# Context phase: when the helper PSUM tiles start using the third "mx3" bank

A Trainium2 kernel in Tile, reviewed for correctness before it was run.

## The reference

~~~python
import jax, jax.numpy as jnp
from jax import lax
import numpy as np
D_MODEL = 2048
BATCH = 1
SEQ = 1024
DEPTH = 1
GRID_W = 64
CTX_LEN = 256
D_INNER = D_MODEL
W_A = D_INNER // 2
W_B = D_INNER - W_A
HG_HEADS = 8
HG_DK = W_A // HG_HEADS
HG_DV = W_A // HG_HEADS
ML_HEADS = 4
ML_DH = W_B // ML_HEADS
CHUNK = 64
CONV_K = 3
N_IN = 5 * W_A + 5 * W_B + 4 * ML_HEADS
ALPHA = (2 * DEPTH) ** 0.25
BETA = (8 * DEPTH) ** -0.25
LN_EPS = 1e-5
NORM_EPS = 1e-6
kernel_name = "hymba_hgrn2_mlstm_bidir_dit_block"
def layer_norm(a, g, b):
    af = a.astype(jnp.float32)
    mu = jnp.mean(af, axis=-1, keepdims=True)
    var = jnp.mean(jnp.square(af - mu), axis=-1, keepdims=True)
    out = (af - mu) * lax.rsqrt(var + LN_EPS) * g.astype(jnp.float32) + b.astype(jnp.float32)
    return out.astype(a.dtype)
def modulate(a, shift, scale):
    af = a.astype(jnp.float32)
    mu = jnp.mean(af, axis=-1, keepdims=True)
    var = jnp.mean(jnp.square(af - mu), axis=-1, keepdims=True)
    n = (af - mu) * lax.rsqrt(var + LN_EPS)
    return (n * (1.0 + scale.astype(jnp.float32)) + shift.astype(jnp.float32)).astype(a.dtype)
def rms_norm(a):
    return a * lax.rsqrt(jnp.mean(jnp.square(a), axis=-1, keepdims=True) + NORM_EPS)
def head_layer_norm(a):
    mu = jnp.mean(a, axis=-1, keepdims=True)
    var = jnp.mean(jnp.square(a - mu), axis=-1, keepdims=True)
    return (a - mu) * lax.rsqrt(var + NORM_EPS)
def heads(a, n_heads):
    return a.reshape(a.shape[:2] + (n_heads, a.shape[-1] // n_heads))
def flip(a):
    return jnp.flip(a, axis=1)
def to_chunks(a):
    bsz, t = a.shape[:2]
    a = a.reshape((bsz, t // CHUNK, CHUNK) + a.shape[2:])
    return jnp.swapaxes(jnp.moveaxis(a, 1, 0), 2, 3)
def from_chunks(o):
    o = jnp.moveaxis(jnp.swapaxes(o, 2, 3), 0, 1)
    return o.reshape((o.shape[0], o.shape[1] * o.shape[2]) + o.shape[3:])
def hgrn2_scan(q, k, v, logf, s0):
    mask = jnp.tril(jnp.ones((CHUNK, CHUNK), dtype=bool))[:, :, None]
    def step(s, inp):
        qc, kc, vc, gc = inp
        b = jnp.cumsum(gc, axis=2)
        o_inter = jnp.einsum('bhtk,bhkv->bhtv', qc * jnp.exp(b), s)
        diff = b[:, :, :, None, :] - b[:, :, None, :, :]
        decay = jnp.exp(jnp.where(mask, diff, -jnp.inf))
        scores = jnp.einsum('bhtk,bhsk,bhtsk->bhts', qc, kc, decay)
        o = o_inter + jnp.einsum('bhts,bhsv->bhtv', scores, vc)
        b_last = b[:, :, -1]
        k_dec = kc * jnp.exp(b_last[:, :, None, :] - b)
        s_new = jnp.exp(b_last)[..., None] * s + jnp.einsum('bhsk,bhsv->bhkv', k_dec, vc)
        return s_new, o
    s_fin, o = lax.scan(step, s0, (to_chunks(q), to_chunks(k), to_chunks(v), to_chunks(logf)))
    return from_chunks(o), s_fin
def mlstm_scan(q, k, v, log_i, log_f, state):
    mask = jnp.tril(jnp.ones((CHUNK, CHUNK), dtype=bool))
    def step(carry, inp):
        c_mat, n_vec, m = carry
        qc, kc, vc, ic, fc = inp
        b = jnp.cumsum(fc, axis=-1)
        log_w = jnp.where(mask, b[..., :, None] - b[..., None, :] + ic[..., None, :], -jnp.inf)
        m_inter = b + m[..., None]
        m_t = jnp.maximum(m_inter, jnp.max(log_w, axis=-1))
        w_inter = jnp.exp(m_inter - m_t)
        w_qk = jnp.exp(log_w - m_t[..., None]) * jnp.einsum('bhtk,bhsk->bhts', qc, kc)
        num = (w_inter[..., None] * jnp.einsum('bhvk,bhtk->bhtv', c_mat, qc)
               + jnp.einsum('bhts,bhsv->bhtv', w_qk, vc))
        den = w_inter * jnp.einsum('bhk,bhtk->bht', n_vec, qc) + jnp.sum(w_qk, axis=-1)
        h = num / jnp.maximum(jnp.abs(den), jnp.exp(-m_t))[..., None]
        m_new = m_t[..., -1]
        w_s = jnp.exp(b[..., -1:] - b + ic - m_new[..., None])
        decay = jnp.exp(b[..., -1] + m - m_new)
        c_new = decay[..., None, None] * c_mat + jnp.einsum('bhsv,bhsk->bhvk', w_s[..., None] * vc, kc)
        n_new = decay[..., None] * n_vec + jnp.einsum('bhs,bhsk->bhk', w_s, kc)
        return (c_new, n_new, m_new), h
    st, h = lax.scan(step, state, (to_chunks(q), to_chunks(k), to_chunks(v), to_chunks(log_i), to_chunks(log_f)))
    return from_chunks(h), st
def short_conv(a, w, b, grid):
    ch = a.shape[-1]
    w = w.astype(jnp.float32)
    if grid:
        rows = a.shape[1] // GRID_W
        img = a.reshape(a.shape[0], rows, GRID_W, ch)
        out = lax.conv_general_dilated(img, w[:, :, None, :], (1, 1), 'SAME',
                                       dimension_numbers=('NHWC', 'HWIO', 'NHWC'), feature_group_count=ch)
        out = out.reshape(a.shape)
    else:
        out = lax.conv_general_dilated(a, w[1][:, None, :], (1,), 'SAME',
                                       dimension_numbers=('NWC', 'WIO', 'NWC'), feature_group_count=ch)
    return jax.nn.silu(out + b.astype(jnp.float32))
def hgrn2_gates(z, lb):
    f = lb + (1.0 - lb) * jax.nn.sigmoid(z)
    return jnp.log(f), 1.0 - f
def zero_states(bsz):
    hg = jnp.zeros((bsz, HG_HEADS, HG_DK, HG_DV), jnp.float32)
    ml = (jnp.zeros((bsz, ML_HEADS, ML_DH, ML_DH), jnp.float32),
          jnp.zeros((bsz, ML_HEADS, ML_DH), jnp.float32),
          jnp.zeros((bsz, ML_HEADS), jnp.float32))
    return (hg, hg, ml, ml)
def mix(u, grid, states, lb, conv_w_l, conv_b_l, gate_b_l, hg_norm_l, ml_norm_l):
    u = u.astype(jnp.float32)
    bsz, t = u.shape[:2]
    splits = [W_A, 2 * W_A, 3 * W_A, 4 * W_A, 5 * W_A,
              5 * W_A + 2 * W_B, 5 * W_A + 3 * W_B, 5 * W_A + 4 * W_B, 5 * W_A + 5 * W_B]
    a_q, a_ff, a_fb, a_i, a_z, b_qk, b_v, b_o, b_z, b_g = jnp.split(u, splits, axis=-1)
    hg_f0, hg_b0, ml_f0, ml_b0 = states
    q_a = heads(jax.nn.silu(a_q), HG_HEADS)
    v_a = heads(a_i, HG_HEADS)
    logf_f, k_f = hgrn2_gates(a_ff, lb[0])
    logf_b, k_b = hgrn2_gates(a_fb, lb[1])
    o_f, hg_f = hgrn2_scan(q_a, heads(k_f, HG_HEADS), v_a, heads(logf_f, HG_HEADS), hg_f0)
    o_b, hg_b = hgrn2_scan(flip(q_a), flip(heads(k_b, HG_HEADS)), flip(v_a), flip(heads(logf_b, HG_HEADS)), hg_b0)
    o_a = rms_norm(o_f + flip(o_b)) * hg_norm_l.astype(jnp.float32).reshape(HG_HEADS, HG_DV)
    y_a = o_a.reshape(bsz, t, W_A) * jax.nn.silu(a_z)
    qk = short_conv(b_qk, conv_w_l, conv_b_l, grid)
    q_m, k_m = jnp.split(qk, 2, axis=-1)
    q_m = heads(q_m, ML_HEADS)
    k_m = heads(k_m, ML_HEADS) * (ML_DH ** -0.5)
    v_m = heads(b_v, ML_HEADS)
    g = b_g.reshape(bsz, t, 4, ML_HEADS) + gate_b_l.astype(jnp.float32)
    log_i_f, log_i_b = g[:, :, 0], g[:, :, 1]
    log_f_f, log_f_b = jax.nn.log_sigmoid(g[:, :, 2]), jax.nn.log_sigmoid(g[:, :, 3])
    h_f, ml_f = mlstm_scan(q_m, k_m, v_m, log_i_f, log_f_f, ml_f0)
    h_b, ml_b = mlstm_scan(flip(q_m), flip(k_m), flip(v_m), flip(log_i_b), flip(log_f_b), ml_b0)
    h = head_layer_norm(h_f + flip(h_b)) * ml_norm_l.astype(jnp.float32).reshape(ML_HEADS, ML_DH)
    y_b = h.reshape(bsz, t, W_B) * jax.nn.sigmoid(b_o) * jax.nn.silu(b_z)
    return jnp.concatenate([y_a, y_b], axis=-1), (hg_f, hg_b, ml_f, ml_b)
def setup_inputs(seed: int = 0) -> dict:
    key = jax.random.key(seed)
    ks = jax.random.split(key, 20)
    f32 = jnp.float32
    x = jax.random.normal(ks[0], (BATCH, SEQ, D_MODEL), f32)
    c = jax.random.normal(ks[1], (BATCH, D_MODEL), f32)
    ctx = jax.random.normal(ks[2], (BATCH, CTX_LEN, D_MODEL), f32)
    c_ctx = jax.random.normal(ks[3], (D_MODEL,), f32)
    w_mod = jax.random.normal(ks[4], (DEPTH, D_MODEL, 3 * D_MODEL), f32) * (0.5 * D_MODEL ** -0.5)
    b_mod = jax.random.normal(ks[5], (DEPTH, 3 * D_MODEL), f32) * 0.02
    w_in = jax.random.normal(ks[6], (DEPTH, D_MODEL, N_IN), f32) * (D_MODEL ** -0.5)
    conv_w = jax.random.normal(ks[7], (DEPTH, CONV_K, CONV_K, 2 * W_B), f32) * (1.0 / CONV_K)
    conv_b = jax.random.normal(ks[8], (DEPTH, 2 * W_B), f32) * 0.02
    hg_lb = jax.random.normal(ks[9], (2, DEPTH + 1, W_A), f32) * 0.1
    ig_b = jax.random.normal(ks[10], (DEPTH, 2, ML_HEADS), f32) * 0.1
    fg_b = jnp.linspace(3.0, 6.0, ML_HEADS, dtype=f32)[None, None, :] + 0.1 * jax.random.normal(ks[11], (DEPTH, 2, ML_HEADS), f32)
    ml_gate_b = jnp.concatenate([ig_b, fg_b], axis=1)
    hg_norm_w = 1.0 + 0.02 * jax.random.normal(ks[12], (DEPTH, W_A), f32)
    ml_norm_w = 1.0 + 0.02 * jax.random.normal(ks[13], (DEPTH, W_B), f32)
    w_out = jax.random.normal(ks[14], (DEPTH, D_INNER, D_MODEL), f32) * (BETA * D_INNER ** -0.5)
    ln_g = 1.0 + 0.02 * jax.random.normal(ks[15], (DEPTH, D_MODEL), f32)
    ln_b = 0.02 * jax.random.normal(ks[16], (DEPTH, D_MODEL), f32)
    return {"x": x, "c": c, "ctx": ctx, "c_ctx": c_ctx, "w_mod": w_mod, "b_mod": b_mod, "w_in": w_in,
            "conv_w": conv_w, "conv_b": conv_b, "hg_lb": hg_lb, "ml_gate_b": ml_gate_b,
            "hg_norm_w": hg_norm_w, "ml_norm_w": ml_norm_w, "w_out": w_out, "ln_g": ln_g, "ln_b": ln_b}
def reference(x, c, ctx, c_ctx, w_mod, b_mod, w_in, conv_w, conv_b, hg_lb, ml_gate_b,
              hg_norm_w, ml_norm_w, w_out, ln_g, ln_b):
    lower = jnp.cumsum(jax.nn.softmax(hg_lb.astype(jnp.float32), axis=1), axis=1)
    states0 = zero_states(ctx.shape[0])
    for layer in range(DEPTH):
        mod_x = jax.nn.silu(c) @ w_mod[layer] + b_mod[layer]
        mod_c = jax.nn.silu(c_ctx) @ w_mod[layer] + b_mod[layer]
        shift_x, scale_x, gate_x = jnp.split(mod_x[:, None, :], 3, axis=-1)
        shift_c, scale_c, gate_c = jnp.split(mod_c, 3, axis=-1)
        lp = (lower[:, layer], conv_w[layer], conv_b[layer], ml_gate_b[layer], hg_norm_w[layer], ml_norm_w[layer])
        u_ctx = modulate(ctx, shift_c, scale_c) @ w_in[layer]
        y_ctx, ctx_states = mix(u_ctx, False, states0, *lp)
        u_x = modulate(x, shift_x, scale_x) @ w_in[layer]
        y_x, _ = mix(u_x, True, ctx_states, *lp)
        x = layer_norm(ALPHA * x + gate_x * (y_x.astype(x.dtype) @ w_out[layer]), ln_g[layer], ln_b[layer])
        if layer < DEPTH - 1:
            ctx = layer_norm(ALPHA * ctx + gate_c * (y_ctx.astype(ctx.dtype) @ w_out[layer]), ln_g[layer], ln_b[layer])
    return x
_first_inputs = setup_inputs
def setup_inputs(seed=0):
    import zlib
    import numpy as np
    out = dict(_first_inputs(seed))
    spreads = {}
    factors = {'ctx': 8.0,
     'c_ctx': 8.0,
     'b_mod': 7.886,
     'conv_w': 20.958,
     'conv_b': 64.0,
     'hg_lb': 8.0,
     'hg_norm_w': 43.115,
     'ml_norm_w': 64.0,
     'ln_g': 7.632,
     'ln_b': 7.976}
    for name, (base, spread) in spreads.items():
        noise = np.random.default_rng([zlib.crc32(name.encode()), seed]).standard_normal(out[name].shape)
        drawn = base * np.exp(spread * noise) if base else spread * noise
        out[name] = __import__('jax').numpy.asarray(drawn.astype(out[name].dtype))
    for name, factor in factors.items():
        out[name] = (out[name] * factor).astype(out[name].dtype)
    return out
_narrow_inputs = setup_inputs
def setup_inputs(seed=0):
    out = dict(_narrow_inputs(seed))
    wider = {'conv_b': 12.0, 'hg_norm_w': 4.26, 'ml_norm_w': 5.34, 'ln_g': 3.17, 'ln_b': 3.12}
    for name, times in wider.items():
        mean = out[name].mean()
        out[name] = (mean + times * (out[name] - mean)).astype(out[name].dtype)
    return out
_drawn_inputs = setup_inputs
def setup_inputs(seed=0):
    import zlib
    import numpy as np
    out = dict(_drawn_inputs(seed))
    spreads = {}
    factors = {}
    for name, (base, spread) in spreads.items():
        noise = np.random.default_rng([zlib.crc32(name.encode()), seed]).standard_normal(out[name].shape)
        drawn = base * np.exp(spread * noise) if base else spread * noise
        out[name] = __import__('jax').numpy.asarray(drawn.astype(out[name].dtype))
    for name, factor in factors.items():
        out[name] = (out[name] * factor).astype(out[name].dtype)
    return out
~~~

## The kernel before

This version deadlocked:

~~~text
DeadlockException: Deadlock detected!
Tile mx_286_1589 (needed by I-1590, InstMatmult from kernel.py::437) is waiting for a slot of tag 'mx3' of pool 'psm' (bufs=1); all of that tag's slots are held by mx_7_130.
Tile xt_518_2766 (needed by I-2767, InstDMACopy from kernel.py::409) is waiting for a slot of tag 'xt' of pool 'ph1' (bufs=2); all of that tag's slots are held by xt_324_1764, xt_336_1822.
Tile c_kt_334_1815 (needed by I-1821, InstTensorCopy from kernel.py::603) is waiting for a slot of tag 'c_kt' of pool 'ph1' (bufs=2); all of that tag's slots are held by c_kt_311_1698, c_kt_322_1757.
Tile c_pr_475_2538 (needed by I-2539, InstMemset from kernel.py::635) is waiting for a slot of tag 'c_pr' of pool 'ph1' (bufs=1); all of that tag's slots are held by c_pr_464_2489.
Tile c_kd_465_2492 (needed by I-2493, InstTensorScalarPtr from kernel.py::646) is waiting for a slot of tag 'c_kd' of pool 'ph1' (bufs=2); all of that tag's slots are held by c_kd_427_2304, c_kd_440_2359.
Tile c_f_540_2876 (needed by I-2877, InstActivation from kernel.py::630) is waiting for a slot of tag 'c_f' of pool 'ph1' (bufs=2); all of that tag's slots are held by c_f_463_2486, c_f_474_2535.
Tile pj_588_3112 (needed by I-3123, InstMatmult from kernel.py::205) is waiting for a slot of tag 'pj' of pool 'psp' (bufs=5); all of that tag's slots are held by pj_352_1896, pj_3_126, pj_500_2670, pj_543_2885, pj_5_128.
[cut]
~~~

Parts that the change does not touch are left out, as marked.

~~~python
from contextlib import nullcontext
import numpy as np
import concourse.bacc as bacc
import concourse.bass as bass
import concourse.tile as tile
from concourse import mybir
from concourse.bass_utils import run_bass_kernel_spmd
F32 = mybir.dt.float32
F32R = mybir.dt.float32r
U8 = mybir.dt.uint8
AF = mybir.ActivationFunctionType
ALU = mybir.AluOpType
PSUM = bass.MemoryType.PSUM
DRAM = bass.MemoryType.DRAM
D = 2048
NT = 1024
NC = 256
KT = 16
P = 128
N_IN = 10256
HH = 8
MH = 4
CQ, CFF, CFB, CI, CZA = 0, 1024, 2048, 3072, 4096
CMQ, CMK, CMV, CMO, CMZ, CG = 5120, 6144, 7168, 8192, 9216, 10240
ALPHA = 2.0 ** 0.25
LN_EPS = 1e-5
NORM_EPS = 1e-6
GW = 64
PW = GW + 2
def view(t, off, dims):
    return bass.AP(t.tensor, t.offset + off, [list(t.ap[0])] + [list(d) for d in dims])
class Body:
    def __init__(self, tc, nc, a):
# ... lines 34 to 37 left out
        self.nmx = 0
        self.mx3 = False
    def nm(self, s):
        self.n += 1
        return f"{s}_{self.n}"
    def mx(self):
        self.nmx += 1
        tag, bufs = ("mx3", 1) if self.mx3 and self.nmx % 3 == 0 else ("mx", 2)
        return self.psm.tile([P, 512], F32, tag=tag, bufs=bufs, name=self.nm("mx"))
    def pj(self, shape):
        return self.psp.tile(shape, F32, tag="pj", name=self.nm("pj"))
    def side(self, gen):
        item = [gen, 0]
        self.sides.append(item)
# ... lines 52 to 68 left out
    def run(self):
        tc = self.tc
        with tc.tile_pool(name="const", bufs=1) as self.cp, \
                tc.tile_pool(name="hts", bufs=1) as self.hp, \
                tc.tile_pool(name="wts", bufs=1) as self.wp, \
                tc.tile_pool(name="dr", bufs=1, space=DRAM) as self.dp:
            with tc.tile_pool(name="psp", bufs=5, space=PSUM) as self.psp, \
                    tc.tile_pool(name="psm", bufs=2, space=PSUM) as self.psm:
                self.setup()
                with tc.tile_pool(name="wgp", bufs=1) as self.gp:
                    with tc.tile_pool(name="ph1a", bufs=1) as self.mp:
                        self.prelude()
                    with tc.tile_pool(name="ph1", bufs=1) as self.mp:
                        self.phase_ctx()
                with tc.tile_pool(name="ph2", bufs=1) as self.mp:
                    self.phase_mlstm()
                with tc.tile_pool(name="ph3", bufs=1) as self.mp:
                    self.phase_hgrn()
            with tc.tile_pool(name="ph4", bufs=1) as self.mp, \
                    tc.tile_pool(name="pso", bufs=8, space=PSUM) as self.psp:
                self.phase_out()
    def setup(self):
        nc, a, cp, dp = self.nc, self.a, self.cp, self.dp
        self.ident = cp.tile([P, P], F32, name="ident")
        self.comb = cp.tile([P, 2], F32, name="comb")
        nc.gpsimd.dma_start(out=self.comb, in_=a["k_comb"])
        self.ones = cp.tile([P, 1], F32, name="ones")
        nc.vector.memset(self.ones, 1.0)
        self.nhalf = cp.tile([P, 8], F32, name="nhalf")
        nc.vector.memset(self.nhalf, -0.5)
        self.colv = cp.tile([P, P], F32, name="colv")
        self.cwt = cp.tile([P, 16, 9], F32, name="cwt")
        self.lb = cp.tile([P, 16], F32, name="lb")
        self.oml = cp.tile([P, 16], F32, name="oml")
        self.modc = cp.tile([P, 2, 16, 2], F32, name="modc")
        self.ccol = cp.tile([P, 16], F32, name="ccol")
        self.cols = cp.tile([P, 3, 8, 8], F32, name="gcols")
        self.gbias = cp.tile([64, 2], F32, name="gbias")
# ... lines 107 to 112 left out
        self.m0 = cp.tile([64, 1], F32, name="m0")
        self.ctx_ws = cp.tile([P, 2, 8], F32, name="ctx_ws")
        self.d_y = dp.tile([2, D, NT], F32R, name="d_y")
        self.d_hs = dp.tile([HH, 2, P, P], F32, name="d_hs")
        self.d_ms = dp.tile([MH, 2, 2, P, 257], F32, name="d_ms")
        self.d_rows = dp.tile([2, 64, NT], F32, name="d_rows")
        self.d_dec = dp.tile([64, 8], F32, name="d_dec")
        self.d_gate = dp.tile([1, D], F32, name="d_gate")
        self.d_oz = dp.tile([1024, NT], F32, name="d_oz")
    def vectors(self):
        nc, a, mp = self.nc, self.a, self.mp
        r0 = mp.tile([P, P], F32, name="vec_r0")
# ... lines 125 to 132 left out
        r1 = mp.tile([P, P], F32, name="vec_r1")
# ... lines 134 to 137 left out
        self.colv1 = mp.tile([P, 32], F32, name="colv1")
# ... lines 139 to 148 left out
        m = mp.tile([P, 2, 8], F32, name="lb_m")
        e0 = mp.tile([P, 2, 8], F32, name="lb_e0")
        e1 = mp.tile([P, 2, 8], F32, name="lb_e1")
# ... lines 152 to 161 left out
    def weights(self, src, cols, k0, nk, deep=False, ahead=True, pool=None):
        nc = self.nc
        wd = sum(w for _, w in cols)
        with self.tc.high_priority() if ahead else nullcontext():
            parts = []
            n2 = nk // 2
            if deep:
# ... lines 169 to 171 left out
                raw = self.hp.tile([P, nk, wd], F32, tag=free[n % 4], name=self.nm("wraw"))
                hi = self.hp.tile([P, nk, wd], F32R, tag=free[4 + n % 6], name=self.nm("whi"))
                lo = self.hp.tile([P, nk, wd], F32R, tag=free[10 + n % 6], name=self.nm("wlo"))
# ... lines 175 to 180 left out
            if pool is None:
                raw = self.wp.tile([P, nk, wd], F32, tag="wraw", bufs=2, name=self.nm("wraw"))
            else:
                raw = pool.tile([P, nk, wd], F32, tag="praw", bufs=6, name=self.nm("wraw"))
# ... lines 185 to 189 left out
            for s in range(2):
                hi = self.wp.tile([P, n2, wd], F32R, tag="whi", bufs=3, name=self.nm("whi"))
                lo = self.wp.tile([P, n2, wd], F32R, tag="wlo", bufs=3, name=self.nm("wlo"))
# ... lines 193 to 197 left out
    def mm3(self, o, hi, lo, xh, xl, start, stop, wst):
        mm = self.nc.tensor.matmul
        if wst:
            mm(o, hi, xh, start=start, stop=False, skip_group_check=True)
            mm(o, hi, xl, start=False, stop=False, skip_group_check=True)
            mm(o, lo, xh, start=False, stop=stop, skip_group_check=True)
        else:
            mm(o, xh, hi, start=start, stop=False, skip_group_check=True)
            mm(o, xh, lo, start=False, stop=False, skip_group_check=True)
            mm(o, xl, hi, start=False, stop=stop, skip_group_check=True)
    def unit_a(self, c0, done, halves=(0, 1)):
        ps = {b: self.pj([P, 512]) for b in halves}
        for kg in range(2):
            parts = self.weights(self.a["w_in"], [(c0, P)], kg * 8, 8)
            for b in halves:
                for kk in range(8):
                    k = kg * 8 + kk
                    self.mm3(ps[b], *parts[kk], *self.xht(k, b), k == 0, k == KT - 1, True)
                    if kk == 3:
                        self.tick()
# ... lines 218 to 239 left out
    def ctx_mm(self, ps, kind, hi, lo, k):
        xh, xl = self.cht(k)
        for j in range(2):
            s = slice(j * P, (j + 1) * P)
            first, last = k == 0 and j == 0, k == KT - 1
            if kind == "a":
                self.mm3(ps[:, j, :], hi[:, s], lo[:, s], xh, xl, first, last, True)
            else:
                self.mm3(ps[:, j, :], hi, lo, xh[:, s], xl[:, s], first, last, False)
# ... lines 249 to 259 left out
    def alloc_ht(self, b):
        self.hth[b] = [self.hp.tile([P, 2, 512], F32R, tag=f"hh{b}{k}", name=self.nm("hh")) for k in range(8)]
        self.htl[b] = [self.hp.tile([P, 2, 512], F32R, tag=f"hl{b}{k}", name=self.nm("hl")) for k in range(8)]
    def prelude(self):
        nc, a, mp = self.nc, self.a, self.mp
        cr = mp.tile([32, P], F32, name="c_rows")
        cs = mp.tile([32, P], F32, name="c_sig")
        with self.tc.high_priority():
# ... lines 268 to 274 left out
            ch = mp.tile([P, 16, 32], F32, name="c_pad32")
# ... lines 276 to 278 left out
        self.wg = self.gp.tile([P, 16, 32], F32R, name="wg")
        gr = mp.tile([P, 16, 16], F32, name="wg_raw")
# ... lines 281 to 285 left out
        units.append(self.psm.tile([P, 2, 256], F32, tag="mx3", bufs=1, name=self.nm("mx")))
# ... lines 287 to 293 left out
        for i in range(2):
            xt = [self.hp.tile([P, 1024], F32, tag=f"hh0{i * 2 + s}", name=self.nm("cx")) for s in range(2)]
# ... lines 296 to 315 left out
    def adaln_cols(self, e, ch):
        nc, a, mp = self.nc, self.a, self.mp
        ps = self.mx()
        for kp in range(8):
            tag = (["hl0%d" % i for i in range(8)] + ["hh0%d" % i for i in range(4, 8)])[self.wslot % 12]
            self.wslot += 1
            raw = self.hp.tile([P, 2, 512], F32, tag=tag, name=self.nm("am_raw"))
# ... lines 323 to 327 left out
            for kk in range(2):
                k = kp * 2 + kk
                o = 32 * (k % 4)
                nc.tensor.matmul(ps[o:o + 32, :], ch[:, k, :], raw[:, kk, :], start=(k < 4), stop=(k >= KT - 4),
                                 skip_group_check=True)
        rows = mp.tile([P, 512], F32, tag="mod_rows", bufs=2, name=self.nm("mod_rows"))
        nc.vector.tensor_copy(rows, ps)
        return rows
    def adaln_mod(self, e, rows):
        nc = self.nc
        pc = self.mx()
        for j in range(4):
            nc.tensor.matmul(pc[:, j * 2:j * 2 + 2], rows[:, j * P:(j + 1) * P], self.comb,
                             start=True, stop=True)
        dst = self.modc[:, :, 2 * e:2 * e + 2, :]
        nc.vector.tensor_tensor(out=dst, in0=pc[:, 0:8].rearrange("p (c j s) -> p c j s", j=2, s=2),
                                in1=view(self.colv1, 2 * e, [[16, 2], [1, 2], [0, 2]]), op=ALU.add)
    def gate_gen(self):
        nc, a, mp = self.nc, self.a, self.mp
        for u in range(8):
            acc = mp.tile([P, 256], F32, tag="m_bc", bufs=3, name=self.nm("gate_acc"))
            c0 = 2 * D + u * 256
            for kg in range(4):
                with self.tc.high_priority():
                    raw = self.wp.tile([P, 4, 256], F32, tag="wraw", bufs=2, name=self.nm("wraw"))
# ... lines 353 to 363 left out
            row = mp.tile([1, 256], F32, tag="m_bc", bufs=3, name=self.nm("gate_row"))
            nc.gpsimd.dma_start(out=row, in_=a["b_mod"][:, c0:c0 + 256])
            pg = self.mx()
            nc.tensor.matmul(pg[0:1, 0:256], self.ones, acc, start=True, stop=True)
            nc.vector.tensor_tensor(out=row, in0=row, in1=pg[0:1, 0:256], op=ALU.add)
            nc.gpsimd.dma_start(out=self.d_gate[:, u * 256:(u + 1) * 256], in_=row)
    def ln_norm(self, xt):
        nc, mp = self.nc, self.mp
        st = mp.tile([P, 4, 6], F32, tag="ln_st", bufs=2, name=self.nm("ln_st"))
# ... lines 373 to 375 left out
        mv = mp.tile([P, 2], F32, tag="ln_mv", bufs=2, name=self.nm("ln_mv"))
        nc.vector.bn_aggr(out=mv, in_=st)
        rs = mp.tile([P, 1], F32, tag="ln_rs", bufs=2, name=self.nm("ln_rs"))
# ... lines 379 to 382 left out
    def ln_kp(self, xa, kp, which, hi, lo):
# ... lines 384 to 391 left out
        raw = mp.tile([P, 2, 256], F32, tag="h_raw", bufs=2, name=self.nm("h_raw"))
# ... lines 393 to 403 left out
    def lat_load(self, i, xa):
        nc, mp = self.nc, self.mp
        for j in range(2):
            xt = mp.tile([P, D], F32, tag="xt", bufs=2, name=self.nm("xt"))
# ... lines 408 to 417 left out
    def gates_gen(self, banks, T, ctx):
        nc, mp = self.nc, self.mp
        V = nc.vector
        CH = 256 if ctx else P
        nch = T // CH
        step = min(T, 512)
        if ctx:
            t6 = [mp.tile([64, T], F32, tag="c_kdt", bufs=6, name=self.nm("g")) for i in range(6)]
        else:
            big = [mp.tile([64, 2, T], F32, tag=t, name=self.nm("g")) for t in ("m_kt", "m_v", "m_kh")]
            t6 = [b[:, i, :] for b in big for i in range(2)]
        li, lf, t1, t2, b, m = t6
        selg = mp.tile([32, 2, 64], F32, tag="selg", name=self.nm("selg"))
        nc.gpsimd.dma_start(out=selg, in_=self.a["k_sel"])
        for bi, ps in enumerate(banks):
            gs = mp.tile([32, 512], F32, tag="g_sb" if ctx else "m_t1", bufs=1 if ctx else 2, name=self.nm("g_sb"))
            nc.scalar.copy(gs[:, :step], ps[0:32, :step])
            for i, dst in ((0, li), (1, lf)):
                pg = self.mx()
                nc.tensor.matmul(pg[0:64, :step], selg[:, i, :], gs[:, :step], start=True, stop=True)
                nc.scalar.activation(out=dst[0:32, bi * step:(bi + 1) * step], in_=pg[0:32, :step],
                                     func=AF.Identity, bias=self.gbias[0:32, i:i + 1])
# ... lines 440 to 452 left out
        if nch > 1:
            nc.gpsimd.memset(view(t1, 0, [[CH, nch]]), 0.0)
        V.tensor_tensor_scan(out=b, data0=t1, data1=lf, initial=0.0, op0=ALU.mult, op1=ALU.add)
        yield
        V.tensor_tensor_scan(out=m, data0=lf, data1=li, initial=0.0 if ctx else self.m0,
                             op0=ALU.add, op1=ALU.max)
        V.tensor_tensor(out=li, in0=li, in1=b, op=ALU.subtract)
        V.tensor_tensor(out=b, in0=b, in1=m, op=ALU.subtract)
        yield
        av, ng = li, b
        a3 = av.rearrange("p (c t) -> p c t", t=CH)
        n3 = ng.rearrange("p (c t) -> p c t", t=CH)
        mv = m.rearrange("p (c t) -> p c t", t=CH)
        nml = mp.tile([64, nch], F32, tag="g_nml", name=self.nm("g_nml"))
        V.tensor_copy(nml, n3[:, :, CH - 1])
        w = t1.rearrange("p (c t) -> p c t", t=CH)
        V.tensor_tensor(out=w, in0=a3, in1=view(nml, 0, [[1, nch], [0, CH]]), op=ALU.add)
        V.tensor_scalar(out=t1, in0=t1, scalar1=0.0, scalar2=None, op0=ALU.min)
        def natural(dst, src, func, scale=1.0):
            nc.scalar.activation(out=dst[0:32], in_=src[0:32], func=func, scale=scale)
            nc.scalar.activation(out=view(dst[32:64], T - 1, [[-1, T]]), in_=src[32:64], func=func, scale=scale)
        natural(t2, t1, AF.Exp)
        if ctx:
            V.tensor_copy(self.m0, m[:, T - 1:T])
            yield
            pg = self.mx()
            for j in range(2):
                nc.tensor.transpose(pg[:, j * 64:(j + 1) * 64], t2[:, j * P:(j + 1) * P], self.ident[0:64, 0:64])
            V.tensor_copy(view(self.ctx_ws, 0, [[8, 2], [4, 2], [1, 4]]),
                          view(pg, 0, [[64, 2], [32, 2], [1, 4]]))
            return
        yield
        mpv = mp.tile([64, nch], F32, tag="g_mp", name=self.nm("g_mp"))
        V.tensor_copy(mpv[:, 0:1], self.m0)
        V.tensor_copy(mpv[:, 1:nch], mv[:, 0:nch - 1, CH - 1])
        dec = mp.tile([64, nch], F32, tag="g_dec", name=self.nm("g_dec"))
        V.tensor_tensor(out=dec, in0=mpv, in1=nml, op=ALU.add)
        V.tensor_scalar(out=dec, in0=dec, scalar1=0.0, scalar2=None, op0=ALU.min)
        nc.scalar.activation(out=dec, in_=dec, func=AF.Exp)
        nc.gpsimd.dma_start(out=self.d_dec, in_=dec)
        an, en = t1, lf
        natural(an, av, AF.Copy)
        natural(en, m, AF.Exp, -1.0)
        nr = li
        natural(nr, ng, AF.Copy)
        nc.gpsimd.dma_start(out=self.d_rows[0], in_=nr)
        yield
        V.tensor_tensor(out=n3, in0=n3, in1=view(mpv, 0, [[1, nch], [0, CH]]), op=ALU.add)
        V.tensor_scalar(out=ng, in0=ng, scalar1=0.0, scalar2=None, op0=ALU.min)
        natural(m, ng, AF.Exp)
        nc.gpsimd.dma_start(out=self.d_rows[1], in_=m)
        for qi, src in enumerate((an, t2, en)):
            yield
            pg = self.mx()
            for c in range(nch):
                nc.tensor.transpose(pg[:, c * 64:(c + 1) * 64], src[:, c * P:(c + 1) * P],
                                    self.ident[0:64, 0:64])
            V.tensor_copy(view(self.cols, qi * 64, [[8, nch], [4, 2], [1, 4]]),
                          view(pg, 0, [[64, nch], [32, 2], [1, 4]]))
    def gates_mm(self, b):
        ps = self.pj([P, 512])
        for k in range(KT):
            xh, xl = self.xht(k, b)
            self.nc.tensor.matmul(ps[0:32, :], self.wg[:, k, :], xh, start=(k == 0), stop=False)
            self.nc.tensor.matmul(ps[0:32, :], self.wg[:, k, :], xl, start=False, stop=(k == KT - 1))
            if k % 6 == 5:
                self.tick()
        return ps
    def phase_ctx(self):
        nc = self.nc
        self.alloc_ht(0)
        self.mx3 = True
        gp = self.mx()
        for k in range(KT):
            xh, xl = self.cht(k)
            nc.tensor.matmul(gp[0:32, 0:256], self.wg[:, k, :], xh, start=(k == 0), stop=False)
            nc.tensor.matmul(gp[0:32, 0:256], self.wg[:, k, :], xl, start=False, stop=(k == KT - 1))
        g = self.side(self.gates_gen([gp], NC, True))
        ks, vs = {}, {}
        prev = {}
        def k_done(h):
            def f(ps):
                ks[h] = self.side(self.ctx_k(h, ps))
            return f
        def v_done(h):
            def f(ps):
                prev[h + 1] = self.side(self.chain([i for i in (g, ks[h], prev.get(h)) if i], self.ctx_v(h, ps)))
            return f
        for h in range(3):
            k_done(h)(self.first[h * 2])
            v_done(h)(self.first[h * 2 + 1])
            self.tick()
        xa = [[] for _ in range(4)]
        lat = [self.side(self.chain([], self.lat_load(0, xa[0]), self.lat_gen(0, xa[0])))]
        self.ctx_unit("a", CMK + 3 * 256, k_done(3))
        self.ctx_unit("b", CMV + 3 * 256, v_done(3))
        self.kds = {}
        fs = []
        for h in range(0, HH, 2):
            if h == 2:
                self.finish(*lat)
                lat = [self.side(self.chain([], self.lat_load(1, xa[1]), self.lat_gen(1, xa[1]),
                                            self.lat_load(2, xa[2]), self.lat_gen(2, xa[2]),
                                            self.lat_load(3, xa[3])))]
            self.ctx_unit("a", CFF + h * P, lambda ps, h=h: fs.append(self.side(self.ctx_f(h, 0, ps))))
            self.ctx_unit("a", CFB + h * P, lambda ps, h=h: fs.append(self.side(self.ctx_f(h, 1, ps))))
            def i_done(ps, h=h):
                self.finish(*fs)
                fs.clear()
                fs.append(self.side(self.ctx_i(h, ps)))
            self.ctx_unit("b", CI + h * P, i_done)
        self.finish(*lat)
        lat = self.side(self.lat_gen(3, xa[3]))
        gb0 = self.gates_mm(0)
        self.finish(*fs)
        self.early = {}
        for c0 in (CMQ, CMQ + P, CMK):
            self.unit_a(c0, lambda b, ps, c0=c0: self.early.__setitem__(c0, ps), (0,))
        self.finish(lat)
        self.gbanks = [gb0, self.gates_mm(1)]
    def ctx_k(self, h, ps):
        nc, mp = self.nc, self.mp
        V = nc.vector
        kk = mp.tile([P, 2, NC], F32, tag="c_k", name=self.nm("c_k"))
        for j in range(2):
            ch = 8 + h * 2 + j
            pad = mp.tile([P, NC + 2], F32, tag="c_pad", bufs=2, name=self.nm("c_pad"))
            V.memset(pad[:, 0:1], 0.0)
            V.memset(pad[:, NC + 1:NC + 2], 0.0)
            nc.scalar.copy(pad[:, 1:NC + 1], ps[:, j, :])
            acc = mp.tile([P, NC], F32, tag="c_acc", name=self.nm("c_acc"))
            V.tensor_scalar(out=acc, in0=pad[:, 0:NC], scalar1=self.cwt[:, ch, 3:4],
                            scalar2=self.colv[:, 48 + ch:49 + ch], op0=ALU.mult, op1=ALU.add)
            for tap in (1, 2):
                V.scalar_tensor_tensor(out=acc, in0=pad[:, tap:tap + NC], scalar=self.cwt[:, ch, 3 + tap:4 + tap],
                                       in1=acc, op0=ALU.mult, op1=ALU.add)
            sg = mp.tile([P, NC], F32, tag="c_sg", name=self.nm("c_sg"))
            nc.scalar.activation(out=sg, in_=acc, func=AF.Sigmoid)
            V.scalar_tensor_tensor(out=kk[:, j, :], in0=acc, scalar=1.0 / 16.0, in1=sg,
                                   op0=ALU.mult, op1=ALU.mult)
            yield
        yield
        kt = mp.tile([P, 2, 256], F32, tag="c_kt", bufs=2, name=self.nm("c_kt"))
        self.c_kt = getattr(self, "c_kt", {})
        self.c_kt[h] = kt
        pt = self.mx()
        for c in range(2):
            for j in range(2):
                nc.tensor.transpose(pt[:, (c * 2 + j) * P:(c * 2 + j + 1) * P],
                                    kk[:, j, c * P:(c + 1) * P], self.ident)
        nc.scalar.copy(kt, pt.rearrange("p (c n) -> p c n", n=256))
    def ctx_v(self, h, psv):
        nc, mp = self.nc, self.mp
        kt = self.c_kt[h]
        for d in range(2):
            vw = mp.tile([P, 2, 257], F32, tag="c_vw", bufs=2, name=self.nm("c_vw"))
            for c in range(2):
                col = self.ctx_ws[:, c, d * 4 + h:d * 4 + h + 1]
                nc.vector.tensor_scalar(out=vw[:, c, 0:256], in0=psv[:, c, :], scalar1=col,
                                        scalar2=None, op0=ALU.mult)
                nc.vector.tensor_copy(vw[:, c, 256:257], col)
            yield
            for j in range(2):
                pu = self.mx()
                for c in range(2):
                    nc.tensor.matmul(pu[:, 0:257], kt[:, c, j * P:(j + 1) * P], vw[:, c, :],
                                     start=(c == 0), stop=(c == 1))
                st = mp.tile([P, 257], F32, tag="c_st", bufs=2, name=self.nm("c_st"))
                nc.scalar.copy(st, pu[:, 0:257])
                nc.gpsimd.dma_start(out=self.d_ms[h, d, j], in_=st)
                yield
    def ctx_f(self, h, d, ps):
        nc, mp = self.nc, self.mp
        V = nc.vector
        for j in range(2):
            hc = d * 8 + h + j
            f = mp.tile([P, NC], F32, tag="c_f", bufs=2, name=self.nm("c_f"))
            nc.scalar.activation(out=f, in_=ps[:, j, :], func=AF.Sigmoid)
            V.tensor_scalar(out=f, in0=f, scalar1=self.oml[:, hc:hc + 1], scalar2=self.lb[:, hc:hc + 1],
                            op0=ALU.mult, op1=ALU.add)
            pr = mp.tile([P, NC + 1], F32, tag="c_pr", name=self.nm("c_pr"))
            one = 0 if d == 1 else NC
            V.memset(pr[:, one:one + 1], 1.0)
            if d == 1:
                V.tensor_tensor_scan(out=pr[:, 1:NC + 1], data0=f, data1=f, initial=1.0,
                                     op0=ALU.mult, op1=ALU.min)
                ex = pr[:, 0:NC]
            else:
                rf = view(f, NC - 1, [[-1, NC]])
                V.tensor_tensor_scan(out=view(pr, NC - 1, [[-1, NC]]), data0=rf, data1=rf,
                                     initial=1.0, op0=ALU.mult, op1=ALU.min)
                ex = pr[:, 1:NC + 1]
            kd = mp.tile([P, NC], F32, tag="c_kd", bufs=2, name=self.nm("c_kd"))
# ... lines 646 to 651 left out
            kt = mp.tile([P, 2, P], F32, tag="c_kdt", bufs=6, name=self.nm("c_kdt"))
            nc.scalar.copy(kt, pt[:, 0:256].rearrange("p (c n) -> p c n", n=P))
            self.kds[h + j, d] = kt
    def ctx_i(self, h, psv):
        nc, mp = self.nc, self.mp
        v = mp.tile([P, 2, 256], F32, tag="c_v", name=self.nm("c_v"))
        nc.scalar.copy(v, psv)
        yield
        for j in range(2):
# ... lines 661 to 665 left out
            st = mp.tile([P, 2, P], F32, tag="c_hst", name=self.nm("c_hst"))
# ... lines 667 to 669 left out
    def phase_mlstm(self):
        nc, mp = self.nc, self.mp
        self.mbias = mp.tile([P, 2, P], F32, name="mbias")
        nc.gpsimd.dma_start(out=self.mbias, in_=self.a["k_mbias"])
        self.tail = None
        for h in range(MH):
            self.mlstm_head(h)
            if h == 0:
                self.gside = self.side(self.gate_gen())
        self.finish(self.tail)
        self.finish(self.gside)
    def mlstm_head(self, h):
# ... lines 682 to 684 left out
        def alloc(which):
            if which not in st:
                st[which] = mp.tile([P, 2, NT], F32, tag=("m_q", "m_kh")[which], name=self.nm("m_qk"))
            return st[which]
        def qk(which, j):
            pads = {}
            def done(b, ps):
                if not pads:
# ... lines 693 to 695 left out
                    pad = mp.tile([P, 18, PW], F32, tag="m_pad", name=self.nm("m_pad"))
# ... lines 697 to 701 left out
                nc.scalar.copy(pad[:, 1 + b * 8:9 + b * 8, 1:65], ps.rearrange("p (r w) -> p r w", w=GW))
                pads[b + 1] = True
                if len(pads) == 3:
                    convs[:] = [self.side(self.conv_gen(which, h * 2 + j, j, pad, alloc(which)))]
            return done
        c0 = (CMQ + h * 256, CMK + h * 256)
        if h == 0:
            gg = self.side(self.gates_gen(self.gbanks, NT, False))
        for which in range(2):
            for j in range(2):
# ... lines 712 to 722 left out
        self.finish(*convs[:0])
        sg = self.side(self.chain(convs, self.scores_gen(st)))
        v1 = mp.tile([P, 8, 257], F32, tag="m_v", name=self.nm("m_v"))
        nc.gpsimd.memset(v1[:, :, 256:257], 1.0)
# ... lines 727 to 729 left out
        hs = mp.tile([P, 8, 256], F32, tag="m_kh", name=self.nm("m_h"))
        sw = self.side(self.sweep_gen(h, st, v1, hs))
        def o_done(so):
            def done(b, ps):
                so[b] = mp.tile([P, 512], F32, tag="m_t1", bufs=2, name=self.nm("m_so"))
                nc.scalar.activation(out=so[b], in_=ps, func=AF.Sigmoid)
            return done
        def z_done(so, r0):
            def done(b, ps):
                V = nc.vector
                t = mp.tile([P, 512], F32, tag="m_t2", name=self.nm("m_sz"))
# ... lines 741 to 749 left out
        self.finish(sw)
        self.tail = self.side(self.my_gen(h, hs))
    def chain(self, items, *gens):
        for it in list(items):
            while it in self.sides:
# ... lines 755 to 758 left out
    def conv_gen(self, which, ch, j, pad, dst):
        nc, mp = self.nc, self.mp
        V = nc.vector
        ch = which * 8 + ch
        for hb in range(2):
            acc = mp.tile([P, 8, GW], F32, tag="m_t1", bufs=2, name=self.nm("m_acc"))
# ... lines 765 to 775 left out
            sg = mp.tile([P, 8, GW], F32, tag="m_t2", name=self.nm("m_sg"))
# ... lines 777 to 781 left out
    def scores_gen(self, st):
        nc, mp = self.nc, self.mp
        q, k = st[0], st[1]
        sc = mp.tile([P, 8, P], F32, tag="m_pad", name=self.nm("m_sc"))
        kt = mp.tile([P, 8, 256], F32, tag="m_kt", name=self.nm("m_kt"))
# ... lines 787 to 805 left out
    def sweep_gen(self, h, st, v1, hs):
        nc, mp = self.nc, self.mp
        V = nc.vector
        q, sc, kt = st[0], st["sc"], st["kt"]
        cn, dec = [], []
        for d in range(2):
            t = mp.tile([P, 2, 257], F32, tag=f"m_cn{d}", name=self.nm("m_cn"))
            nc.gpsimd.dma_start(out=t, in_=self.d_ms[h, d].rearrange("j p n -> p j n"))
            cn.append(t)
            t = mp.tile([P, 8], F32, tag=f"m_dec{d}", name=self.nm("m_dec"))
            nc.gpsimd.dma_start(out=t, in_=self.d_dec[d * 32 + h:d * 32 + h + 1, :].to_broadcast([P, 8]))
            dec.append(t)
        def prep(step, d):
            c = step if d == 0 else 7 - step
            ci = d * 4 + h
            bc = mp.tile([P, 2, P], F32, tag="m_bc", bufs=3, name=self.nm("m_bc"))
# ... lines 822 to 824 left out
            w = mp.tile([P, P], F32, tag="m_w", bufs=2, name=self.nm("m_w"))
# ... lines 826 to 829 left out
            qs = mp.tile([P, 2, P], F32, tag="m_qs", bufs=2, name=self.nm("m_qs"))
# ... lines 831 to 833 left out
            if step < 7:
                vw = mp.tile([P, 257], F32, tag="m_vw", bufs=2, name=self.nm("m_vw"))
                nc.scalar.activation(out=vw, in_=v1[:, c, :], func=AF.Copy, scale=self.cols[:, 1, c, ci:ci + 1])
            return c, w, qs, vw
        def norm(c):
            s = mp.tile([P, 6], F32, tag="m_st", bufs=2, name=self.nm("m_st"))
            V.bn_stats(out=s, in_=hs[:, c, :])
            mv = mp.tile([P, 2], F32, tag="m_mv", bufs=2, name=self.nm("m_mv"))
            V.bn_aggr(out=mv, in_=s)
            rs = mp.tile([P, 1], F32, tag="m_rs", bufs=2, name=self.nm("m_rs"))
# ... lines 844 to 851 left out
        for i, (step, d) in enumerate(seq):
            c, w, qs, vw = nxt
            po = self.mx()
            nc.tensor.matmul(po[:, 0:257], w, v1[:, c, :], start=True, stop=False)
            for j in range(2):
                nc.tensor.matmul(po[:, 0:257], qs[:, j, :], cn[d][:, j, :], start=False, stop=(j == 1))
            pus = []
            if step < 7:
                for j in range(2):
                    pu = self.mx()
                    nc.tensor.matmul(pu[:, 0:257], kt[:, c, j * P:(j + 1) * P], vw, start=True, stop=True)
                    pus.append(pu)
            if i + 1 < len(seq):
# ... lines 865 to 868 left out
            r_ = mp.tile([P, 1], F32, tag="m_r", bufs=2, name=self.nm("m_r"))
# ... lines 870 to 883 left out
    def put_y(self, pt, scale, gate, yt, r0, g, tag, n):
# ... lines 885 to 887 left out
        for i in range(2):
            hl.append(mp.tile([P, 512], F32R, tag=tag, bufs=n, name=self.nm("yhl")))
# ... lines 890 to 893 left out
    def my_gen(self, h, hs):
        nc, mp = self.nc, self.mp
        for j in range(2):
            for g in range(2):
                r0 = h * 256 + j * P
                gt = mp.tile([P, 512], F32, tag="m_t2", name=self.nm("m_gt"))
# ... lines 900 to 905 left out
    def phase_hgrn(self):
        nc, mp = self.nc, self.mp
        self.lvl = mp.tile([P, 5, 32], U8, name="lvl")
        lf = mp.tile([P, 5, 32], F32, tag="h_sc", name="lvl_f")
# ... lines 910 to 915 left out
    def hgrn_head(self, h):
        nc, mp = self.nc, self.mp
        V = nc.vector
        T = NT
        st = {}
        def q_done(b, ps):
            if b == 0:
                self.finish(self.tail)
                st["qq"] = mp.tile([P, 2, T], F32, tag="h_qq", name=self.nm("h_qq"))
                st["kk"] = mp.tile([P, 2, T], F32, tag="h_kk", name=self.nm("h_kk"))
                st["ff"] = mp.tile([P, 2, T], F32, tag="h_ff", name=self.nm("h_ff"))
            sg = mp.tile([P, 512], F32, tag="h_t1", bufs=2, name=self.nm("h_sg"))
# ... lines 928 to 942 left out
        self.unit_a(CFB + h * P, f_done(1))
        lv = self.side(self.levels_gen(st))
        v = mp.tile([P, 8, P], F32, tag="h_v", name=self.nm("h_v"))
        vt = mp.tile([P, T], F32, tag="h_z", name=self.nm("h_vt"))
        turns = []
        def i_done(b, ps):
            nc.scalar.copy(vt[:, b * 512:(b + 1) * 512], ps)
            turns.append(self.side(self.v_gen(v, vt, b)))
        self.unit_a(CI + h * P, i_done)
        zt = []
        def z_done(b, ps):
            if not zt:
                self.finish(*turns)
                zt.append(mp.tile([P, T], F32, tag="h_z", name=self.nm("h_z")))
# ... lines 957 to 960 left out
        self.finish(lv)
        self.tail = self.side(self.hout_gen(h, st, v, zt[0]))
    def v_gen(self, v, vt, b):
        yield
# ... lines 965 to 969 left out
    def levels_gen(self, st):
        nc, mp = self.nc, self.mp
        V = nc.vector
        T = NT
        qq, kk, ff = st["qq"], st["kk"], st["ff"]
        sc = mp.tile([P, T], F32, tag="h_sc", name=self.nm("h_sc"))
        st["sc"] = sc
        def kmix(lv, g):
            B = 1 << lv
            km = mp.tile([P, 512], F32, tag="h_t2", bufs=3, name=self.nm("h_km"))
# ... lines 980 to 982 left out
        TW, NQ = 32, 4
        scd = mp.tile([P, 8, TW], F32, tag="h_scd", name=self.nm("h_scd"))
        s3 = sc.rearrange("p (c t) -> p c t", t=P)
        def tiles(kms, rhs, n):
            pt = self.mx()
            p3 = pt[:, 0:8 * n].rearrange("p (c t) -> p c t", t=n)
            for c in range(8):
                cc = (c % 4) * P
                for j in range(NQ):
                    q0 = j * TW
                    nc.tensor.matmul(p3[q0:q0 + TW, c, :], kms[c // 4][:, cc + q0:cc + q0 + TW], rhs(c * P, j),
                                     start=True, stop=True, skip_group_check=True)
            return p3
        kss = []
        for g in range(2):
            s = slice(g * 512, (g + 1) * 512)
            ks = mp.tile([P, 512], F32, tag="h_t1", bufs=2, name=self.nm("h_ks"))
# ... lines 1000 to 1010 left out
        for lv in range(7):
            B = 1 << lv
# ... lines 1013 to 1052 left out
    def hout_gen(self, h, st, v, zt):
        nc, mp = self.nc, self.mp
        V = nc.vector
        T = NT
        qq, kk, ff, sc = st["qq"], st["kk"], st["ff"], st["sc"]
        S = []
        for d in range(2):
            sa = mp.tile([P, 8, P], F32, tag=f"h_S{d}", name=self.nm("h_S"))
# ... lines 1061 to 1063 left out
        for d, g in ((0, 0), (1, 1), (0, 1), (1, 0)):
            pu = self.mx()
            for c in range(4):
                cc = (g * 4 + c) * P
                nc.tensor.matmul(pu[:, c * P:(c + 1) * P], kk[:, d, cc:cc + P], v[:, g * 4 + c, :],
                                 start=True, stop=True)
            for i in range(4):
                c = g * 4 + (i if d == 0 else 3 - i)
# ... lines 1072 to 1080 left out
        for g in range(2):
            po = self.mx()
            for c in range(4):
                cc = g * 4 + c
                o = po[:, c * P:(c + 1) * P]
                nc.tensor.matmul(o, sc[:, cc * P:(cc + 1) * P], v[:, cc, :], start=True, stop=False)
                nc.tensor.matmul(o, qq[:, 1, cc * P:(cc + 1) * P], S[0][:, cc, :], start=False, stop=False)
                nc.tensor.matmul(o, qq[:, 0, cc * P:(cc + 1) * P], S[1][:, cc, :], start=False, stop=True)
            pos.append(po)
        ys = []
        for g in range(2):
            po = pos[g]
            ss = mp.tile([P, 4], F32, tag="h_ss", bufs=2, name=self.nm("h_ss"))
            y = mp.tile([P, 4, P], F32, tag="h_t1", bufs=2, name=self.nm("h_y"))
# ... lines 1095 to 1103 left out
        for g in range(2):
# ... lines 1105 to 1107 left out
            yt = mp.tile([P, 512], F32, tag="h_t1", bufs=2, name=self.nm("yt"))
            self.put_y(pt, self.colv[:, 64 + h:65 + h], zt[:, g * 512:(g + 1) * 512], yt, h * P, g, "h_t2", 3)
            yield
    def phase_out(self):
# ... lines 1112 to 1115 left out
        for b in range(2):
            for i, kp in enumerate(self.order):
                hi = self.hp.tile([P, 2, 512], F32R, tag=f"hh{b}{i}", name=self.nm("yh"))
                lo = self.hp.tile([P, 2, 512], F32R, tag=f"hl{b}{i}", name=self.nm("yl"))
# ... lines 1120 to 1125 left out
    def out_group(self, t0, n, last):
        nc, a, mp = self.nc, self.a, self.mp
        V = nc.vector
        wd, nu = 512, D // 512
        res = [mp.tile([P, D], F32, tag="res", bufs=4, name=self.nm("res")) for _ in range(n)]
        for i in range(n):
            nc.scalar.dma_start(out=res[i], in_=a["x"][(t0 + i) * P:(t0 + i + 1) * P, :])
        st = [mp.tile([P, nu, 6], F32, tag="o_st", bufs=4, name=self.nm("o_st")) for _ in range(n)]
        if n == 2 and not last:
            self.lng = mp.tile([P, D], F32, tag="res", bufs=4, name=self.nm("lng"))
            self.lnb = mp.tile([P, D], F32, tag="res", bufs=4, name=self.nm("lnb"))
            nc.gpsimd.dma_start(out=self.lng, in_=a["ln_g"].to_broadcast([P, D]))
            nc.gpsimd.dma_start(out=self.lnb, in_=a["ln_b"].to_broadcast([P, D]))
        for u in range(nu):
            c0 = u * wd
            gb = mp.tile([P, wd], F32, tag="o_gb", bufs=2, name=self.nm("o_gb"))
            nc.gpsimd.dma_start(out=gb, in_=self.d_gate[:, c0:c0 + wd].to_broadcast([P, wd]))
            def evac(i, p, u=u, c0=c0, gb=gb):
                rv = res[i][:, c0:c0 + wd]
                t = mp.tile([P, wd], F32, tag="o_t", bufs=2, name=self.nm("o_t"))
# ... lines 1146 to 1153 left out
    def out_norm(self, t0, n, last, res, st, nu, tiles):
        nc, a, mp = self.nc, self.a, self.mp
        V = nc.vector
        mvs = {}
        for i in tiles:
            mv = mp.tile([P, 2], F32, tag="o_mv", bufs=4, name=self.nm("o_mv"))
            V.bn_aggr(out=mv, in_=st[i][:, 0:nu, :])
            rs = mp.tile([P, 1], F32, tag="o_rs", bufs=4, name=self.nm("o_rs"))
# ... lines 1162 to 1164 left out
        for q in range(4):
# ... lines 1166 to 1168 left out
            else:
                lg = mp.tile([P, 512], F32, tag="o_g", bufs=2, name=self.nm("lng"))
                lb = mp.tile([P, 512], F32, tag="o_b", bufs=2, name=self.nm("lnb"))
                nc.gpsimd.dma_start(out=lg, in_=a["ln_g"][:, s].to_broadcast([P, 512]))
                nc.gpsimd.dma_start(out=lb, in_=a["ln_b"][:, s].to_broadcast([P, 512]))
            for i in tiles:
                mv, rs = mvs[i]
                rv = res[i][:, s]
                if last and i == 1 and q == 0:
                    nb = mp.tile([P, 1], F32, tag="o_nb", name=self.nm("o_nb"))
# ... lines 1179 to 1230 left out
_CONST = constants()
_SHAPES = {"x": (NT, D), "c": (1, D), "ctx": (NC, D), "c_ctx": (D,), "w_mod": (D, 3 * D), "b_mod": (1, 3 * D),
# ... lines 1233 to 1235 left out
def kernel(**inputs):
# ... lines 1237 to 1241 left out
    for n, v in arrays.items():
        dn = f"in_{n}_dram"
        aps[n] = nc.dram_tensor(dn, v.shape, mybir.dt.from_np(v.dtype), kind="ExternalInput").ap()
        feed[dn] = v
    aps["out"] = nc.dram_tensor("out_0_dram", (NT, D), F32, kind="ExternalOutput").ap()
# ... lines 1247 to 1253 left out
~~~

## The change

The prelude leaves the last of six projection results (V of head 2) in the single "mx3" bank, and `ctx_v(2)` is the last reader of that bank. The earlier version let `gates_gen` ask for the bank while `ctx_v(2)` was itself chained behind the gates, which closed a slot cycle. The change drops the early `self.mx3 = True` and sets the flag from a small side generator chained on `prev[3]`. Until head 2's V work has been emitted, all helper tiles share the two "mx" banks; after that the third bank joins the rotation.

~~~diff
--- before.py
+++ after.py
@@ -520,9 +520,8 @@
         return ps
     def phase_ctx(self):
         nc = self.nc
         self.alloc_ht(0)
-        self.mx3 = True
         gp = self.mx()
         for k in range(KT):
             xh, xl = self.cht(k)
             nc.tensor.matmul(gp[0:32, 0:256], self.wg[:, k, :], xh, start=(k == 0), stop=False)
@@ -536,8 +535,10 @@
             return f
         def v_done(h):
             def f(ps):
                 prev[h + 1] = self.side(self.chain([i for i in (g, ks[h], prev.get(h)) if i], self.ctx_v(h, ps)))
+                if h == 2:
+                    self.side(self.chain([prev[3]], self.mx3_gen()))
             return f
         for h in range(3):
             k_done(h)(self.first[h * 2])
             v_done(h)(self.first[h * 2 + 1])
@@ -569,8 +570,11 @@
         for c0 in (CMQ, CMQ + P, CMK):
             self.unit_a(c0, lambda b, ps, c0=c0: self.early.__setitem__(c0, ps), (0,))
         self.finish(lat)
         self.gbanks = [gb0, self.gates_mm(1)]
+    def mx3_gen(self):
+        self.mx3 = True
+        yield
     def ctx_k(self, h, ps):
         nc, mp = self.nc, self.mp
         V = nc.vector
         kk = mp.tile([P, 2, NC], F32, tag="c_k", name=self.nm("c_k"))
~~~

## The check

The check is the build for the chip, then a run in the instruction-level simulator with its race detector on. The run must end, and the outputs must be finite and agree with the reference within bounds. The ways it can end:

A. it passes
B. a data race: two accesses to the same memory (SBUF, PSUM or DRAM) that nothing orders, a PSUM bank conflict among them
C. a semaphore race: a wait that different increments can meet, or an increment or clear that is not ordered with a wait and can change what the wait sees
D. deadlock or hang: instructions wait on each other for ever, whether the build finds the cycle, the simulator stops, or the run times out
E. NaN or inf turns up in an output or on the way
F. wrong values: finite, but they differ from the reference by more than the check allows
G. a read of memory that was never written or still holds another tile's data, or an access out of bounds
H. the build refuses the kernel: no space, an operand or instruction that the hardware rules do not allow, or a check of the builder such as low-precision accumulation
I. the chip stops the program with an error

## The review, before the run

**Old cycle.** `gates_gen` needed "mx3", which held `first[5]`. That tile is freed by `ctx_v(2)`, which is chained on `g`. The flag is now set only once `prev[3]` has left `sides`. Every later "mx3" tile therefore follows the last read of `first[5]` in code order, and this cycle is gone.

**Bank budget.** 5 "pj" + 2 "mx" + 1 "mx3" makes 8 banks, which fits PSUM.

**What the change takes away.** Until the flag flips, `mx()` has two slots instead of three. The question is which tiles can hold an "mx" slot for long.
- `gp`, `pg` and the `pu` tiles of `ctx_v` are evacuated in the step that fills them or the next, into `g_sb`, the gate rows, `ctx_ws` or `c_st`. None of those wait on a later "mx" tile.
- `ctx_k` differs. Its `pt` is evacuated by `nc.scalar.copy(kt, ...)`, and `kt` is tag "c_kt" with `bufs=2`. The slots go to heads 0 and 1, so head 2's copy cannot start until `ctx_v(0)` has read `c_kt` of head 0 for the last time. That read is the `pu` matmul at d=1, j=1.
- The old report shows this wait: `c_kt_334` is blocked at the copy, behind `c_kt_311` and `c_kt_322`.

So `pt` of head 2 pins one "mx" slot until `ctx_v(0)` ends, and `pt` of head 3 pins another in the same way. With two slots, the order of first writes within the tag decides the outcome.

**Trip count.** The tile numbers in the old report fit a tick that advances every side once, with four ticks per `ctx_unit`. Ticks 1–3 are in the `h` loop.
- Tick 4: `pt` of head 0. Tick 5: `pt` of head 1. Tick 6: last `pg` of `g`, then `pt` of head 2.
- Tick 7: `ctx_v(0)` makes its first `vw`. `ctx_k(3)` takes its first step, because the unit's `done` runs before its last tick.
- Tick 8: `pu` (d0, j0). Tick 9: `pu` (d0, j1).
- Tick 10: second `vw`; `ctx_k(3)` reaches its fourth step and creates `pt` of head 3.
- Tick 11: `pu` (d1, j0). Tick 12: `pu` (d1, j1).

Continuing this count lands on `c_kd_427` and `c_kd_440`, exactly as the report names them. The new side creates no tiles, so the order is unchanged.

**The cycle now.** Tiles of one tag are first written in code order, so `pt` of head 3 takes its slot before `pu` (d1, j0).
1. `pt` of head 2 holds one "mx" slot and waits for a "c_kt" slot.
2. `pt` of head 3 holds the other and waits for the "c_kt" slot after that. Its `kk` is available, since `c_k` is freed once head 2's transposes have run.
3. `pu` (d1, j0) and (d1, j1) wait for an "mx" slot.
4. Both "c_kt" slots wait for work that comes after `pu` (d1, j0): head 0's for `pu` (d1, j1), head 1's for `ctx_v(1)`, whose tiles come later still.

A third rotating bank would let the `pu` tiles pass. The flag cannot help: it flips only after `ctx_v(2)`, around tick 28. Reordering other ready work cannot help either, because every link is a slot or a data dependence.

**Checked and harmless.** `mx3_gen` is a proper generator and `prev[3]` is assigned before the chain uses it. `nmx` keeps counting, so the later rotation is unaffected. In `sweep_gen` one `po` and two `pu` are consecutive and land on two "mx" and one "mx3". No arithmetic, shape, dtype or DMA changes. Data races and PSUM conflicts are left to the automatic ordering, which this does not bypass.

**Least trusted place:** `pt = self.mx()` in `ctx_k` for heads 2 and 3, with "mx" at two slots and "c_kt" at two.

Chances: A 5%, B 1%, C 1%, D 89%, E 0.5%, F 1%, G 1%, H 1%, I 0.5%.

Forecast: D.

## The result

The version deadlocked.

~~~text
DeadlockException: Deadlock detected!
Tile xt_518_2766 (needed by I-2767, InstDMACopy from kernel.py::409) is waiting for a slot of tag 'xt' of pool 'ph1' (bufs=2); all of that tag's slots are held by xt_324_1764, xt_336_1822.
Tile c_kt_334_1815 (needed by I-1821, InstTensorCopy from kernel.py::607) is waiting for a slot of tag 'c_kt' of pool 'ph1' (bufs=2); all of that tag's slots are held by c_kt_311_1698, c_kt_322_1757.
Tile mx_389_2098 (needed by I-2099, InstMatmult from kernel.py::622) is waiting for a slot of tag 'mx' of pool 'psm' (bufs=2); all of that tag's slots are held by mx_335_1816, mx_383_2058.
Tile c_vw_446_2396 (needed by I-2397, InstTensorScalarPtr from kernel.py::615) is waiting for a slot of tag 'c_vw' of pool 'ph1' (bufs=2); all of that tag's slots are held by c_vw_379_2042, c_vw_415_2243.
Tile c_pr_475_2538 (needed by I-2539, InstMemset from kernel.py::639) is waiting for a slot of tag 'c_pr' of pool 'ph1' (bufs=1); all of that tag's slots are held by c_pr_464_2489.
Tile c_kd_465_2492 (needed by I-2493, InstTensorScalarPtr from kernel.py::650) is waiting for a slot of tag 'c_kd' of pool 'ph1' (bufs=2); all of that tag's slots are held by c_kd_427_2304, c_kd_440_2359.
Tile c_f_540_2876 (needed by I-2877, InstActivation from kernel.py::634) is waiting for a slot of tag 'c_f' of pool 'ph1' (bufs=2); all of that tag's slots are held by c_f_463_2486, c_f_474_2535.
Tile pj_631_3325 (needed by I-3336, InstMatmult from kernel.py::201) is waiting for a slot of tag 'pj' of pool 'psp' (bufs=5); all of that tag's slots are held by pj_352_1896, pj_500_2670, pj_543_2885, pj_588_3112, pj_5_128.
Tile c_v_630_3323 (needed by I-3324, InstTensorCopy from kernel.py::662) is waiting for a slot of tag 'c_v' of pool 'ph1' (bufs=1); all of that tag's slots are held by c_v_499_2668.
Tile whi_646_3387 (needed by I-3389, InstTensorCopy from kernel.py::194) is waiting for a slot of tag 'whi' of pool 'wts' (bufs=3); all of that tag's slots are held by whi_633_3328, whi_635_3332, whi_644_3383.
Tile wraw_659_3477 (needed by I-3478, InstDMACopy from kernel.py::187) is waiting for a slot of tag 'wraw' of pool 'wts' (bufs=2); all of that tag's slots are held by wraw_643_3381, wraw_652_3433.
If the tiles on a line above must be live at the same time, raise bufs= for their tag or give some of them another tag.
  line 1251, in kernel: with tile.TileContext(nc) as tc:
~~~

## The repair

A later version passed the same check. Against the failing version:

~~~diff
--- before.py
+++ after.py
@@ -525,19 +525,20 @@
         for k in range(KT):
             xh, xl = self.cht(k)
             nc.tensor.matmul(gp[0:32, 0:256], self.wg[:, k, :], xh, start=(k == 0), stop=False)
             nc.tensor.matmul(gp[0:32, 0:256], self.wg[:, k, :], xl, start=False, stop=(k == KT - 1))
         g = self.side(self.gates_gen([gp], NC, True))
         ks, vs = {}, {}
         prev = {}
         def k_done(h):
             def f(ps):
-                ks[h] = self.side(self.ctx_k(h, ps))
+                gen = self.ctx_k(h, ps)
+                ks[h] = self.side(self.chain([prev[h - 1]], gen) if h > 1 else gen)
             return f
         def v_done(h):
             def f(ps):
                 prev[h + 1] = self.side(self.chain([i for i in (g, ks[h], prev.get(h)) if i], self.ctx_v(h, ps)))
                 if h == 2:
                     self.side(self.chain([prev[3]], self.mx3_gen()))
             return f
         for h in range(3):
             k_done(h)(self.first[h * 2])
~~~

## Why

**The fault.** In `ctx_k` the helper bank `pt = self.mx()` is filled by four transposes and emptied by `nc.scalar.copy(kt, ...)`. That copy is the first write of `kt`, tag "c_kt", `bufs=2`. For head 2 the copy must wait for a "c_kt" slot, and the bank stays taken meanwhile. The slots come free only through `ctx_v`, whose `pu = self.mx()` needs the same tag "mx", also with two slots. With `self.mx3 = True` moved behind `ctx_v(2)`, every helper tile in this stretch uses "mx".

**Which tiles.**
- In the version before, `gates_gen` was stuck at mx_286, so `ctx_ws` was never written, no `ctx_v` could run, and no "c_kt" tile could have been freed. Its holders c_kt_311 and c_kt_322 are therefore heads 0 and 1, and c_kt_334 is head 2. The same names return here.
- c_kt_334_1815 is followed by mx_335_1816. Four transposes take I-1817 to I-1820, and the copy is I-1821, the instruction the message names. So mx_335 is `pt` of head 2.
- mx_389 is needed by the matmul at line 622, which is in `ctx_v`. The heads of `ctx_v` are chained, and c_kt_311 is still held, so head 0's last read of it has not run. mx_389 is a `pu` of head 0. Which `d` it belongs to is not printed.
- mx_383 is not tied to an instruction. Among the tags listed as waiting, only "c_kt" is the destination that empties a helper bank in the code shown, which leaves `pt` of head 3. The review's tick count gives the same.

**The cycle.** In code order mx_335 comes first, then mx_383, then mx_389.
1. mx_335 holds an "mx" slot and waits for c_kt_334's slot. mx_383 holds the other, with its copy queued behind in the same tag.
2. mx_389, later in code order, waits for an "mx" slot.
3. c_kt_311 is released only after head 0's last `pu`, which is mx_389 or later. c_kt_322 is released by `ctx_v(1)`, later still.

The earlier holders wait for a slot that only later work frees, and that work waits for the holders. Most other lines of the message ("c_vw", "pj" and the rest) read as work backed up behind this. The holders of "xt" cannot be traced, because `lat_gen` and `ln_kp` are largely left out.

**The repair.** `prev[h + 1]` is the side of `ctx_v(h)`, so `self.chain([prev[h - 1]], gen) if h > 1` puts `ctx_k(2)` behind `ctx_v(0)` and `ctx_k(3)` behind `ctx_v(1)`. Every `pu` that reads the "c_kt" tile two heads back is now emitted before the `pt` whose copy reuses that slot. The copy that empties the bank then no longer waits on a `pu` later in code order. Heads 0 and 1 need no chain, since there are two slots. This cures the order; it adds no memory and silences nothing. `gen = self.ctx_k(h, ps)` only names the generator. The `mx3_gen` lines stay as they were.

**Not settled.** Whether the older version, without its "mx3" cycle, would have met this one was not run. Raising `bufs` of "c_kt" to 4 might also break the cycle, if space allows; not run.

## On a chip

The build raised the exception, so there is no program to put on a chip. Were such an order built as plain waits, it would be an unsatisfiable set of dependencies, which the Trainium skill's page "Debugging Trainium Hangs" names as a cause of hangs; this was not run.

## The review in hindsight

The review forecast D and named the cycle. The deciding step was to ask what each user of "mx" needs before its bank can be emptied: "`pt` of head 2 pins one "mx" slot until `ctx_v(0)` ends, and `pt` of head 3 pins another in the same way." Placing head 3's `pt` ahead of head 0's remaining `pu` tiles then closed the loop. The message agrees: mx_335 and mx_383 hold the slots, and mx_389 waits at the `pu` matmul. It also used the earlier report well, where c_kt_334 was already waiting.

One aside is not established: "A third rotating bank would let the `pu` tiles pass." `mx()` fixes the tag by `self.nmx % 3` when the tile is requested, so a `pu` goes to "mx3" only when its count falls there. By the review's own list, leaving aside requests made in left-out lines, the two `pt` tiles are three requests apart and get the same tag. If that tag is "mx", one of the next two `pu` tiles also asks for "mx" and is stuck. The forecast did not depend on this.

## What to carry to other kernels

When a change takes a slot away from a shared helper tag, list for each user the tile that its evacuation writes, and check whether that tile may itself have to wait for a slot. For a helper bank whose evacuation waits on a tag with N slots, check whether it is requested before the code that reads the tile N uses back; if that code draws on the same helper tag, the two can wait on each other once the helper slots run out. After one deadlock cycle is removed, go through the other waiting lines of its report: here the "c_kt" wait listed beside the first cycle became a link of the next.
